# A change to a kernel

A Trainium2 kernel in raw Bass. Each change is traced through the code before it is run; then its result is given, and at the end why.

## The inputs

From the reference program:

~~~python
D_MODEL = 1024
BATCH = 1
SEQ = 1024
DEPTH = 1
DEC_BATCH = 8
DEC_SEQ = 4
PAST_LEN = 2048
PAGE_SIZE = 128
D_MIX = D_MODEL
D_A = D_MIX // 2
N_BLK_A = 8
BLK_W_A = D_A // N_BLK_A
CONV_W = 4
RG_C = 8.0
D_B = D_MIX - D_A
HEAD_DIM = 64
N_HEADS_B = D_B // HEAD_DIM
DILATED_CFG = ((128, 1), (512, 4), (2048, 16))
WIN_MAX = max(w for w, _ in DILATED_CFG)
Q_BLK = 128
ROPE_THETA = 10000.0
N_GROUPS = 4
N_EXP_PER_GROUP = 4
N_EXPERTS = N_GROUPS * N_EXP_PER_GROUP
TOP_K_INNER = 2
D_EXPERT = 512
DN_ALPHA = (2.0 * DEPTH) ** 0.25
DN_BETA = (8.0 * DEPTH) ** -0.25
LN_EPS = 1e-5
NEG_INF = -1e30
kernel_name = "hymba_rglru_dilated_hmoe_step"
F32 = jnp.float32
~~~

The reference program's inputs, by name, type and shape:

~~~text
x_prompt: float32 [1, 1024, 1024]
x_sample: float32 [8, 4, 1024]
state_conv: float32 [8, 3, 512]
state_rglru: float32 [8, 512]
cache_win_k: float32 [8, 2048, 8, 64]
cache_win_v: float32 [8, 2048, 8, 64]
c_prompt: float32 [1, 1024]
c_sample: float32 [8, 1024]
w_ada: float32 [1024, 6144]
b_ada: float32 [6144]
w_in: float32 [1024, 2560]
conv_w: float32 [4, 512]
conv_b: float32 [512]
w_rg_a: float32 [8, 64, 64]
b_rg_a: float32 [8, 64]
w_rg_x: float32 [8, 64, 64]
b_rg_x: float32 [8, 64]
rg_lambda: float32 [512]
g_norm_a: float32 [512]
g_norm_b: float32 [512]
w_out: float32 [1024, 1024]
ln1_g: float32 [1024]
ln1_b: float32 [1024]
w_router_group: float32 [1024, 4]
b_router_group: float32 [4]
w_router_expert: float32 [4, 1024, 4]
b_router_expert: float32 [4, 4]
w_exp_gate: float32 [16, 1024, 512]
w_exp_up: float32 [16, 1024, 512]
w_exp_down: float32 [16, 512, 1024]
ln2_g: float32 [1024]
ln2_b: float32 [1024]
~~~

## The kernel

This version passes the check below. Parts that the changes do not touch are left out, as marked.

~~~python
import math
from contextlib import ExitStack
import numpy as np
import concourse.bass as bass
from concourse import mybir
F32 = mybir.dt.float32
F32R = mybir.dt.float32r
I32 = mybir.dt.int32
ALU = mybir.AluOpType
ACT = mybir.ActivationFunctionType
X = mybir.AxisListType.X
P = 128
D = 1024
KD = D // P
SEQ = 1024
NT = SEQ // P
B = 8
TS = 4
NS = B * TS
TOK = SEQ + NS
DA = 512
CT = DA // P
# ... lines 23 to 26 left out
PAST = 2048
# ... lines 28 to 33 left out
NG = 4
# ... lines 35 to 41 left out
NEAR = 512
FARM = (PAST - NEAR) // 16
SKEYS = NEAR + TS * FARM + NS
# ... lines 45 to 49 left out
    def __init__(self, sem, unit=1, credit=0):
        self.sem, self.unit, self.credit = sem, unit, credit
    def at(self, events):
        value = (events + self.credit) * self.unit
        assert not isinstance(value, int) or value > 0, "no wait is needed here"
        return value
# ... lines 56 to 64 left out
    def link(self, ins):
        self.after(ins)
        self.last()
# ... lines 68 to 84 left out
def program(nc, a, out, dram):
    ctx = ExitStack()
    with ctx:
# ... lines 88 to 90 left out
        ident = sb("ident", [P, P])
        cols = sb("cols", [P, 40])
        silu = sb("silu", [P, KD, NSEQ])
        s_ring0 = [Sem(nc.alloc_semaphore(f"ring{j}"), 16) for j in range(4)]
# ... lines 95 to 144 left out
def front(nc, a, out, dram, ident, cols, silu, ga, ssq, qT, kT, v_all, at_q, at_v, s_cache):
    CV, CB, BA, BX, LM = 0, 16, 20, 24, 28
    CH = TOK // 3
    RING, RAW = 6, 2
    PIECE = 4 * P * KD
# ... lines 150 to 163 left out
    with ExitStack() as ctx:
        new_sem = block_semaphores(nc, ctx)
        sb = lambda n, s, dt=F32: ctx.enter_context(nc.sbuf_tensor(n, s, dt))
        ps = lambda n, s: ctx.enter_context(nc.psum_tensor(n, s, F32))
        place = lambda n, s, offset: nc.alloc_sbuf_tensor_at(n, s, F32, offset=offset)
        S = lambda n, unit=1: Sem(new_sem(n), unit)
# ... lines 170 to 189 left out
        tmp = place("n_tmp", [P, 2, DB], at_wa)
# ... lines 191 to 199 left out
        rows = place("rows", [40, P], at_wl + 5 * PIECE + 3072)
        mod = place("mod", [P, 2, HALF], at_wl + 3 * PIECE)
        slot = lambda i: at_q + 4 * TOK * i
# ... lines 203 to 206 left out
        sq = place("sq", [P, TOK], at_v + 2 * 4256 + 4 * TOK)
# ... lines 208 to 211 left out
        s_c = S("n_c", 16)
# ... lines 213 to 223 left out
        s_z = S("n_z")
# ... lines 225 to 231 left out
        s_mm = S("n_mm")
# ... lines 233 to 271 left out
        rows_of = lambda t: P if t < NT else NS
# ... lines 273 to 440 left out
            def squares(c):
                pe.wait_ge(s_sq.sem, s_sq.at(c + 1))
                src = sq if c < CT - 1 else sq3
                pe.wait_ge(s_z.sem, s_z.at(5))
                for t in range(NTT):
                    n = rows_of(t)
                    last = nc.tensor.matmul(psQ[0:n, t * CT + c:t * CT + c + 1], src[:, t * P:t * P + n], one[:, :], start=True, stop=True)
                last.then_inc(s_ss.sem, s_ss.unit)
# ... lines 449 to 453 left out
            def product(n):
                section, t = divmod(n, NTT)
                rows_n = rows_of(t)
                if n < 12:
                    pe.wait_ge(s_ae.sem, s_ae.at(len(EARLY) - 1 + n // 3))
                elif n - 6 < NTT:
                    pe.wait_ge(s_va.sem, s_va.at(n - 5))
                else:
                    pe.wait_ge(s_rp.sem, s_rp.at(n - 5 - NTT))
                for k in range(KD):
                    m = len(BLOCKS) + 4 * section + k // 2
                    if t == 0 and k % 2 == 0:
                        pe.wait_ge(s_wl.sem, s_wl.at(m + 1))
                    cols_w = slice((k % 2) * DB, (k % 2 + 1) * DB)
                    lh, ll = (u[:, k, t * P:t * P + rows_n] for u in (uh, ul))
                    rh, rl = (w[:, m % RING, cols_w] for w in (wh, wl))
                    dst = psA[0:rows_n, n % 6, :]
                    nc.tensor.matmul(dst, lh, rh, start=(k == 0), stop=False)
                    nc.tensor.matmul(dst, lh, rl, start=False, stop=False)
                    last = nc.tensor.matmul(dst, ll, rh, start=False, stop=(k == KD - 1))
                    if t == NT and k % 2 == 1 and k < KD - 1:
                        last.then_inc(s_pp.sem, s_pp.unit)
                last.then_inc(s_q.sem, s_q.unit)
# ... lines 477 to 705 left out
            def lower(n):
                v.wait_ge(s_wh.sem, s_wh.at(n + 1))
                nc.vector.tensor_tensor(wl[:, n % RING, :], wr[:, n % RAW, :], wh[:, n % RING, :], ALU.subtract).then_inc(s_wl.sem, s_wl.unit)
# ... lines 709 to 876 left out
def attention(nc, a, out, dram, ident, silu, qT, kT, v_all, ybT, ring0, s_ring0):
    FIRST = 2 * D // MW
    GROUPS = (NMOD * D // MW - FIRST) // QUAD
    RING = 4
    STEPS = PAIRS * NT
    PIECES = GROUPS * KD
    assert STEPS == 2 * PIECES
    HALF = 4
    with ExitStack() as ctx:
        new_sem = block_semaphores(nc, ctx)
        sb = lambda n, s, dt=F32: ctx.enter_context(nc.sbuf_tensor(n, s, dt))
        ps = lambda n, s: ctx.enter_context(nc.psum_tensor(n, s, F32))
        S = lambda n, unit=1: Sem(new_sem(n), unit)
        bias = sb("bias", [P, SEQ])
        lg = sb("lg", [P, 3, 2, SEQ])
        pT = sb("pT", [P, 2, 2, NT, P])
# ... lines 893 to 896 left out
        rden = sb("rden", [P, 2, 2])
        psS = ps("a_psS", [P, 2, 2, 512])
# ... lines 899 to 911 left out
        s_mm = S("a_mm")
# ... lines 913 to 924 left out
        s_o = S("a_o")
        s_y = S("a_y")
        block = ctx.enter_context(nc.Block())
        rows = [divmod(s, NT) for s in range(STEPS)]
# ... lines 929 to 995 left out
            def values(s):
                p, t = rows[s]
                for j in range(2):
                    pe.wait_ge(s_tc[j].sem, s_tc[j].at(chunk0[s + 1]))
                if s >= 1:
                    pe.wait_ge(s_y.sem, s_y.at(s))
                for b in range(t + 1):
                    for hh in range(2):
                        last = nc.tensor.matmul(psY[HD * hh:HD * hh + HD, 0, :], v_all[:, b, (2 * p + hh) * HD:(2 * p + hh + 1) * HD],
                                                pT[:, s % 2, hh, b, :], start=(b == 0), stop=(b == t))
                last.then_inc(s_o.sem, s_o.unit)
# ... lines 1007 to 1093 left out
        def _(act):
            def exponential(s, hh):
                t = rows[s][1]
                keys = (t + 1) * P
# ... lines 1098 to 1136 left out
def sampling(nc, a, ident, qT, kT, v_all, ya, ybT, ssq, at_v, split, ring0, s_ring0, s_wo):
    G = B // 4
    KT_ = 8
    RING = 10
    PIECES = 8 * 2 * G
    NPC = 4 * 2 * G
    NW = 4
    with ExitStack() as ctx:
        new_sem = block_semaphores(nc, ctx)
        sb = lambda n, s, dt=F32: ctx.enter_context(nc.sbuf_tensor(n, s, dt))
        ps = lambda n, s: ctx.enter_context(nc.psum_tensor(n, s, F32))
        place = lambda n, s, offset, dt=F32: nc.alloc_sbuf_tensor_at(n, s, dt, offset=offset)
        S = lambda n, unit=1: Sem(new_sem(n), unit)
        ring1 = sb("s_ring", [P, RING - 4, 4, DB])
        wo = ring0["wo"]
        yah, ybh, yal, ybl = (split[n] for n in ("yah", "ybh", "yal", "ybl"))
        sq = place("s_sqb", [P, CT, SEQ], at_v)
        kTs = sb("s_kTs", [P, 2, 4, PAIRS, P])
# ... lines 1155 to 1157 left out
        lg = sb("s_lg", [P, SKEYS])
        pT = sb("s_pT", [P, KT_ + 1, P])
        own = sb("s_own", [P, DB])
        om = sb("s_om", [P, DB])
# ... lines 1162 to 1164 left out
        rden = sb("s_rden", [P, G])
        ones = sb("s_ones", [P, P])
        half = sb("s_half", [P, NT])
        rab = sb("s_rab", [P, 2, NT])
        dg = sb("s_dg", [P, NT, P])
        psK = ps("s_psK", [P, 4, PAIRS, P])
        psS = ps("s_psS", [P, 2, 512])
        psP = ps("s_psP", [P, 4, P])
        psO = ps("s_psO", [P, DB])
        s_in = S("s_in", 16)
        s_b = S("s_b", 16)
        s_ring = [*s_ring0, *(S(f"s_r{j}", 16) for j in range(4, RING))]
        s_z = S("s_z")
# ... lines 1178 to 1180 left out
        s_ka = S("s_ka")
        s_kd = S("s_kd")
        s_sc = S("s_sc")
        s_so = S("s_so")
        s_lg = S("s_slg")
        s_pr = S("s_spr")
        s_pt = S("s_pt")
        s_pc = S("s_pc")
        s_pv = S("s_pv")
        s_o = S("s_o")
        s_r = S("s_r")
        s_om = S("s_om")
# ... lines 1193 to 1195 left out
        s_sqs = S("s_sqs")
        s_sum = S("s_sum")
        s_rab = S("s_rab")
        s_dg = S("s_dg")
        s_bc = S("s_bc")
# ... lines 1201 to 1206 stand in the diff
        keys = near + [NS]
        start = at + [SKEYS - NS]
        ROUNDS = ((0, 1, 2, 3), (4, 5, 6, 7), (8,))
        slot = lambda n: ring0["slots"][:, n % RING, :, :] if n % RING < 4 else ring1[:, n % RING - 4, :, :]
        k_piece = lambda g, h, c: 8 * g + 4 * h + c
        v_piece = lambda g, h, c: NPC + 8 * g + 4 * h + c
        def consumed(n):
            kind, rest = divmod(n, NPC)
            g, h, c = rest // 8, rest // 4 % 2, rest % 4
# ... lines 1216 to 1243 stand in the diff
            for i in range(NW):
                sp.dma_start(wo[:, i, :], w[:, CT + i, :]).then_inc(s_wo[i].sem, s_wo[i].unit)
        @block.gpsimd
        def _(pool):
            nc.gpsimd.memset(qz[:, :, :, :], 0.0).then_inc(s_z.sem, s_z.unit)
            nc.gpsimd.memset(half[:, :], -0.5).then_inc(s_z.sem, s_z.unit)
# ... lines 1250 to 1255 left out
        def _(pe):
# ... lines 1257 to 1283 left out
            def own_scores(g):
                pe.wait_ge(s_own.sem, s_own.at(1))
                lo = SKEYS - NS
                for p in range(PAIRS):
                    for c in range(4):
                        last = nc.tensor.matmul(psS[NS * c:NS * (c + 1), 1, lo - 512:SKEYS - 512], qz[:, 4 * g + c, p, :], kown[:, p, :],
                                                start=(p == 0), stop=(p == PAIRS - 1))
# ... lines 1291 to 1310 stand in the diff
                            if i % 4 == 0:
                                pe.wait_ge(s_ring[piece % RING].sem, s_ring[piece % RING].at(piece // RING + 1))
# ... lines 1313 to 1323 stand in the diff
                pe.wait_ge(s_lg.sem, s_lg.at(G))
                if g >= 1:
                    pe.wait_ge(s_yy.sem, s_yy.at(g))
                for p in range(PAIRS):
                    last = nc.tensor.matmul(psS[:, 0, p * NS:(p + 1) * NS], om[:, p * P:(p + 1) * P], sel[:, g, :], start=True, stop=True)
                last.then_inc(s_y.sem, s_y.unit)
# ... lines 1330 to 1350 stand in the diff
                    broadcast(0, (psO[:, :], psP[:, :, :].rearrange("p t m -> p (t m)")))
                if KT_ + 2 <= u <= KT_ + 4:
# ... lines 1353 to 1365 stand in the diff
            def evict(u):
                n = near[u % KT_]
# ... lines 1368 to 1370 left out
                nc.scalar.copy(kTs[:, u % 2, 0:2, :, 0:n], psK[:, 0:2, :, 0:n]).then_inc(s_ka.sem, s_ka.unit)
            def upper(x, c):
                act.wait_ge(s_ma.sem, s_ma.at(2 * CT * x + 2 * c + 2))
                if x == 0 and c == 0:
                    act.wait_ge(s_q.sem, s_q.at(1))
# ... lines 1376 to 1384 stand in the diff
                    upper(0, u - 7)
                if u == KT_ + 1:
                    act.wait_ge(s_lg.sem, s_lg.at(1))
                    nc.scalar.activation(lg[:, :], lg[:, :], ACT.Exp, scale=-1.0, bias=mn[:, 0:1], accum_out=den[:, 0:1]).then_inc(s_pr.sem, s_pr.unit)
# ... lines 1389 to 1401 stand in the diff
            def evict(u):
                n = near[u % KT_]
# ... lines 1404 to 1406 left out
                nc.vector.tensor_copy(kTs[:, u % 2, 2:4, :, 0:n], psK[:, 2:4, :, 0:n]).then_inc(s_kd.sem, s_kd.unit)
            def mask(g):
                v.wait_ge(s_so.sem, s_so.at(g + 1))
# ... lines 1410 to 1412 left out
                nc.vector.tensor_tensor_reduce(
                    out=lg[:, :], in0=psS[:, :, :].rearrange("p a n -> p (a n)")[:, 0:SKEYS], in1=bias[:, :],
# ... lines 1415 to 1433 stand in the diff
                if x >= 1:
                    v.wait_ge(s_bc.sem, s_bc.at(x))
                nc.vector.tensor_tensor(dg[:, :, :], ident[:, :].unsqueeze(1).to_broadcast([P, NT, P]),
                                        rab[:, x, :].unsqueeze(2).to_broadcast([P, NT, P]), ALU.mult).then_inc(s_dg.sem, s_dg.unit)
            def scale(x, c, parts):
                v.wait_ge(s_bc.sem, s_bc.at(x + 1))
                if x == 1:
                    v.wait_ge(s_sq.sem, s_sq.at(CT))
                y = (ya, ybT)[x]
                for j, p in enumerate(parts):
                    nc.vector.tensor_tensor(y[:, c, 512 * j:512 * (j + 1)], y[:, c, 512 * j:512 * (j + 1)], p, ALU.mult).then_inc(s_ma.sem, s_ma.unit)
            def lower(x, c):
                v.wait_ge(s_hi.sem, s_hi.at(CT * x + c + 1))
                src, hi, dst = ((ya, yah, yal), (ybT, ybh, ybl))[x]
                nc.vector.tensor_tensor(dst[:, c, 0:SEQ], src[:, c, 0:SEQ], hi[:, c, 0:SEQ], ALU.subtract)
            def weigh(g):
                nc.vector.reciprocal(rden[:, g:g + 1], den[:, g:g + 1]).then_inc(s_r.sem, s_r.unit)
                v.wait_ge(s_r.sem, s_r.at(g + 1))
                v.wait_ge(s_o.sem, s_o.at(g + 1))
# ... lines 1453 to 1459 stand in the diff
                src = psS[:, 0, 0:PAIRS * NS].rearrange("p (c n) -> p c n", c=PAIRS)
                if g == 0:
                    nc.vector.tensor_copy(ybT[:, :, SEQ:TOK], src).then_inc(s_yy.sem, s_yy.unit)
# ... lines 1463 to 1466 left out
            for p in range(PAIRS):
                for hh in range(2):
                    part = slice(64 * hh, 64 * hh + 64)
# ... lines 1470 to 1474 left out
            first = [psO[:, :], psP[:, :, :].rearrange("p t m -> p (t m)")]
            for u in range(KT_ * G):
                evict(u)
                if u == 1:
                    diagonal(0)
# ... lines 1480 to 1485 stand in the diff
                if u == KT_ + 2:
# ... lines 1487 to 1502 stand in the diff
def mixing(nc, a, out, dram, ident, cols, ya, ybT, ssq, logits, at_v, split, ring0, s_wo):
    GA = 32
    NTT = NT + 1
    NL = NG + NE
    with ExitStack() as ctx:
        new_sem = block_semaphores(nc, ctx)
        sb = lambda n, s, dt=F32: ctx.enter_context(nc.sbuf_tensor(n, s, dt))
        ps = lambda n, s: ctx.enter_context(nc.psum_tensor(n, s, F32))
        place = lambda n, s, offset, dt=F32: nc.alloc_sbuf_tensor_at(n, s, dt, offset=offset)
        S = lambda n, unit=1: Sem(new_sem(n), unit)
# ... lines 1513 to 1516 left out
        rest = sb("x_wo_rest", [P, KD // 2, D])
        wo = lambda i: ring0["wo"][:, i, :] if i < KD // 2 else rest[:, i - KD // 2, :]
        wol = place("x_wol", [P, KD, D], at_w, F32R)
        yah, ybh, yal, ybl = (split[n] for n in ("yah", "ybh", "yal", "ybl"))
        woh = sb("x_woh", [P, KD, D], F32R)
        u2 = place("x_u2", [P, 2, D], at_v)
# ... lines 1523 to 1526 left out
        mods = {k: sb(f"x_{k}", [P, D]) for k in names}
        modq = {k: sb(f"xs_{k}", [NS, D]) for k in names}
        lng = sb("x_lng", [P, D])
        lnb = sb("x_lnb", [P, D])
# ... lines 1531 to 1535 left out
        ones = place("x_ones", [NS, P], at_v + 16 * D + 512)
        sqs = place("x_sqs", [P, CT, NS], at_v + 16 * D + 1024)
        rq = sb("x_rq", [NS, 2])
        dq = place("x_dq", [NS, 2, NS], at_v + 16 * D + 1536)
        half = sb("x_half", [NS, 2])
        eps = sb("x_eps", [P, 1])
        col = sb("x_col", [P, 5, NTT])
        psA = ps("x_psA", [P, 2, 2, 512])
        psU = ps("x_psU", [P, KD, P])
        psL = ps("x_psL", [P, 512])
# ... lines 1546 to 1551 stand in the diff
        s_sqs = S("x_sqs")
        s_ss = S("x_ss")
# ... lines 1554 to 1556 left out
        s_mq = S("x_mq")
        s_wh = S("x_wh")
        s_wl = S("x_wl")
        s_yh = S("x_yh")
# ... lines 1561 to 1563 left out
        s_mm = S("x_mm")
        s_zg = S("x_zg")
        s_z = S("x_z")
        s_ch = new_sem("x_ch")
# ... lines 1568 to 1572 left out
        s_n = S("x_n")
        s_gain = S("x_gain")
        s_x1 = S("x_x1")
        s_u2 = S("x_u2")
        s_ut = S("x_ut")
# ... lines 1578 to 1581 left out
        s_lo = S("x_lo")
        s_o1 = [S(f"x_o1{p}", 16) for p in range(2)]
# ... lines 1584 to 1590 stand in the diff
        sample = slice(SEQ, TOK)
        SUM, NM, SS, RS, NB = range(5)
        one_of = lambda i, t: col[0:rows_of(t), i, t:t + 1]
        @block.sync
        def _(sp):
# ... lines 1596 to 1598 left out
            def load(t):
                if t >= 2:
                    sp.wait_ge(s_z.sem, s_z.at(t - 1))
                sp.dma_start(xt[0:rows_of(t), t % 2, :], xp[t * P:(t + 1) * P, :] if t < NT else xsm).then_inc(s_x[t % 2].sem, s_x[t % 2].unit)
            def store(t):
                n = rows_of(t)
                sp.wait_ge(s_x1.sem, s_x1.at(t + 1))
                sp.dma_start(dram["x1"][t * P:t * P + n, :], x1[0:n, t % 2, :]).then_inc(s_o1[t % 2].sem, s_o1[t % 2].unit)
                sp.wait_ge(s_u2.sem, s_u2.at(t + 1))
# ... lines 1608 to 1620 stand in the diff
            for g in range(NG):
# ... lines 1622 to 1627 stand in the diff
                store(t)
            for s in (s_o1, s_o2):
# ... lines 1630 to 1632 left out
        def _(pool):
# ... lines 1634 to 1636 left out
            nc.gpsimd.memset(wr[:, :, :], 0.0).then_inc(s_z0.sem, s_z0.unit)
            nc.gpsimd.memset(ones[:, :], 1.0).then_inc(s_z0.sem, s_z0.unit)
# ... lines 1639 to 1648 stand in the diff
                pool.wait_ge(s_gain.sem, s_gain.at(t + 1))
                nc.gpsimd.tensor_tensor(x1[0:n, par, :], x1[0:n, par, :], lnb[0:n, :], ALU.add).then_inc(s_x1.sem, s_x1.unit)
        @block.vector
        def _(v):
# ... lines 1653 to 1663 left out
            def sample_diagonal():
                v.wait_ge(s_rab.sem, s_rab.at(1))
                nc.vector.tensor_tensor(dq[:, :, :], ident[0:NS, 0:NS].unsqueeze(1).to_broadcast([NS, 2, NS]),
                                        rq[:, :].unsqueeze(2).to_broadcast([NS, 2, NS]), ALU.mult).then_inc(s_dq.sem, s_dq.unit)
            def sample_rows():
                v.wait_ge(s_bq.sem, s_bq.at(1))
                v.wait_ge(s_sq.sem, s_sq.at(1))
# ... lines 1671 to 1676 stand in the diff
            def selector():
# ... lines 1678 to 1694 stand in the diff
                nc.vector.tensor_tensor(zt, psA[0:n, par, :, :].rearrange("p a n -> p (a n)"), m["gt1"][0:n, :], ALU.mult).then_inc(s_zg.sem, s_zg.unit)
                v.wait_ge(s_zg.sem, s_zg.at(t + 1))
                v.wait_ge(s_x[par].sem, s_x[par].at(t // 2 + 1))
                nc.vector.scalar_tensor_tensor(out=zt, in0=xt[0:n, par, :], scalar=ALPHA, in1=zt, op0=ALU.mult, op1=ALU.add,
                                               accum_out=one_of(SUM, t)).then_inc(s_z.sem, s_z.unit)
# ... lines 1700 to 1707 left out
            def modulate(t):
                n, par = rows_of(t), t % 2
                m = mods if t < NT else modq
                v.wait_ge(s_n.sem, s_n.at(t + 1))
                if t >= 2:
                    v.wait_ge(s_o2[par].sem, s_o2[par].at(t // 2))
                    v.wait_ge(s_ut.sem, s_ut.at(t - 1))
                st.link(nc.vector.tensor_tensor(u2[0:n, par, :], z[0:n, par, :], m["sc2"][0:n, :], ALU.mult))
# ... lines 1716 to 1721 stand in the diff
            for i in range(KD):
# ... lines 1723 to 1725 left out
                if i == 3:
# ... lines 1727 to 1743 stand in the diff
        def _(act):
            def upper_w(i):
                k = FEATURES[i]
                act.wait_ge(s_w[i].sem, s_w[i].at(1))
                nc.scalar.activation(woh[:, i, :], wo(i), ACT.Copy, scale=cols[:, GA + k:GA + k + 1]).then_inc(s_wh.sem, s_wh.unit)
# ... lines 1749 to 1754 left out
            def normalize(t):
                zt = z[0:rows_of(t), t % 2, :]
                act.wait_ge(s_nb.sem, s_nb.at(t + 1))
                nc.scalar.activation(zt, zt, ACT.Identity, scale=one_of(RS, t), bias=one_of(NB, t)).then_inc(s_n.sem, s_n.unit)
            def turned_u(t):
                n = rows_of(t)
                act.wait_ge(s_ut.sem, s_ut.at(t + 1))
                if t >= 1:
                    act.wait_ge(s_l.sem, s_l.at(t))
                nc.scalar.copy(u2T[:, :, 0:n], psU[:, :, 0:n]).then_inc(s_ue.sem, s_ue.unit)
            def partial(t):
# ... lines 1766 to 1769 left out
                nc.scalar.copy(lt[:, 0:n], psL[:, 0:n]).then_inc(s_lt.sem, s_lt.unit)
            act.wait_ge(s_e.sem, s_e.at(1))
# ... lines 1772 to 1785 stand in the diff
            partial(NT)
        @block.tensor
        def _(pe):
            def squares():
                pe.wait_ge(s_sq.sem, s_sq.at(1))
                pe.wait_ge(s_z0.sem, s_z0.at(5))
                for c in range(CT):
                    last = nc.tensor.matmul(psR[0:NS, 0:1], sqs[:, c, :], one[:, :], start=(c == 0), stop=(c == CT - 1))
                last.then_inc(s_sqs.sem, s_sqs.unit)
# ... lines 1795 to 1807 stand in the diff
                    for left, right in ((hi, woh), (hi, wol), (lo, woh)):
# ... lines 1809 to 1815 stand in the diff
                if t >= 1:
                    pe.wait_ge(s_ue.sem, s_ue.at(t))
                for k in range(KD):
                    last = nc.tensor.transpose(psU[:, k, 0:n], u2[0:n, t % 2, k * P:(k + 1) * P], ident[0:n, 0:n])
                last.then_inc(s_ut.sem, s_ut.unit)
            def router(t):
                n = rows_of(t)
                pe.wait_ge(s_c.sem, s_c.at(NC))
                pe.wait_ge(s_ue.sem, s_ue.at(t + 1))
                if t >= 1:
                    pe.wait_ge(s_lt.sem, s_lt.at(t))
                for k in range(KD):
                    j = k % 4
                    last = nc.tensor.matmul(psL[32 * j:32 * (j + 1), 0:n], wr[:, k, :], u2T[:, k, 0:n], start=(k < 4), stop=(k >= 4))
                last.then_inc(s_l.sem, s_l.unit)
            def gather(t):
                n = rows_of(t)
                pe.wait_ge(s_lt.sem, s_lt.at(t + 1))
                pe.wait_ge(s_sel.sem, s_sel.at(1))
                if t >= 1:
                    pe.wait_ge(s_lo.sem, s_lo.at(t))
                else:
                    pe.wait_ge(s_mq.sem, s_mq.at(2))
# ... lines 1839 to 1855 stand in the diff
    NTT = NT + 1
    with ExitStack() as ctx:
        new_sem = block_semaphores(nc, ctx)
        sb = lambda n, s, dt=F32: ctx.enter_context(nc.sbuf_tensor(n, s, dt))
        ps = lambda n, s: ctx.enter_context(nc.psum_tensor(n, s, F32))
        S = lambda n, unit=1, credit=0: Sem(new_sem(n), unit, credit)
        ranks = sb("ranks", [P, 4])
        valid = sb("valid", [P, NTT])
        before = sb("before", [P, P])
        ones = sb("ones_r", [P, P])
# ... lines 1866 to 1893 left out
        slot = sb("slot_f", [P, 2, NTT])
# ... lines 1895 to 1904 left out
        s_z = S("o_z", 16)
# ... lines 1906 to 1927 left out
        def _(pool):
# ... lines 1929 to 1932 left out
            for t in range(NTT):
                rows = P if t < NT else NS
# ... lines 1935 to 2013 left out
            nc.vector.tensor_copy(route["slot"][:, :, :], slot[:, :, :]).then_inc(s_slot.sem, s_slot.unit)
# ... lines 2015 to 2026 left out
def experts(nc, a, out, dram, ident, route, ew):
    with ExitStack() as ctx:
        new_sem = block_semaphores(nc, ctx)
        sb = lambda n, s, dt=F32: ctx.enter_context(nc.sbuf_tensor(n, s, dt))
        ps = lambda n, s: ctx.enter_context(nc.psum_tensor(n, s, F32))
        S = lambda n, unit=1, credit=0: Sem(new_sem(n), unit, credit)
# ... lines 2033 to 2071 left out
        s_o = [S(f"e_o{p}", 16, 1) for p in range(2)]
# ... lines 2073 to 2272 left out
            def product(dst, left, right, first, last):
                nc.tensor.matmul(dst, left[H_], right[H_], start=first, stop=False)
                nc.tensor.matmul(dst, left[L_], right[H_], start=False, stop=False)
                return nc.tensor.matmul(dst, left[H_], right[L_], start=False, stop=last)
# ... lines 2277 to 2334 left out
def finish(nc, a, out, dram, ident, route, s_cache=None, cached=0):
# ... lines 2336 to 2338 left out
    with ExitStack() as ctx:
        new_sem = block_semaphores(nc, ctx)
        sb = lambda n, s, dt=F32: ctx.enter_context(nc.sbuf_tensor(n, s, dt))
        ps = lambda n, s: ctx.enter_context(nc.psum_tensor(n, s, F32))
        S = lambda n, unit=1: Sem(new_sem(n), unit)
        gt = sb("f_gt", [P, D])
        gq = sb("f_gq", [NS, D])
        lng = sb("f_lng", [P, D])
        lnb = sb("f_lnb", [P, D])
# ... lines 2348 to 2355 left out
        s_gt = S("f_gt", 16)
        s_gq = S("f_gq", 16)
        s_lg = S("f_lng", 16)
# ... lines 2359 to 2366 left out
        s_z = S("f_z")
# ... lines 2368 to 2372 left out
        s_n = S("f_n")
        s_g = S("f_g")
        s_o = S("f_o")
        s_out = S("f_out", 16)
        modrow = dram["mod"]
        block = ctx.enter_context(nc.Block())
        rows_of = lambda t: P if t < NT else NS
# ... lines 2380 to 2407 left out
                        in_offset=bass.IndirectOffsetOnAxis(ap=route["slot"][0:n, k, t:t + 1], axis=0)).then_inc(s_y[t].sem, s_y[t].unit)
# ... lines 2409 to 2480 left out
            def normalize(t):
                zt = z[0:rows_of(t), t % LAG, :]
                act.wait_ge(s_nb.sem, s_nb.at(t + 1))
                nc.scalar.activation(zt, zt, ACT.Identity, scale=one(RS, t), bias=one(NB, t)).then_inc(s_n.sem, s_n.unit)
# ... lines 2485 to 2518 left out
        own = n[None, :] // TS == 4 * g + c[:, None]
# ... lines 2520 to 2546 left out
def kernel(**inputs):
# ... lines 2548 to 2554 left out
    dram = {n: nc.dram_tensor(f"scratch_{n}", s, F32, kind="Internal").ap() for n, s in _SCRATCH}
# ... lines 2556 to 2558 left out
~~~

## The check

Each version is built for the chip and then run in the instruction-level simulator with its race detector on. The run must end, and the outputs must be finite and agree with the reference within bounds. A version can fail by a data race, a semaphore race, a deadlock, NaN or inf, wrong values, a read of memory that it has not written, or a refusal by the build. The simulator fills memory that was never written with NaN and refuses most reads of bytes that still belong to an earlier tile. The race detector takes semaphore waits and drains, with what follows from them, as order. Queue order serves between TensorE's matmuls and transposes, except in the row-tile case below; on another engine it does not order a compute instruction's write after an earlier compute instruction's read, whatever the distance. It also counts as data races, when nothing orders them, two engines on one PSUM bank and 32-partition quadrant, reads included; two matmuls from different row tiles of one tiling mode into one bank and quadrant; and two Pool instructions in which different Q7 cores both read or both write the same 16 partitions, the cores being counted from each operand's start partition. A wait on an engine's compute instruction covers its earlier compute instructions. Most reads of SBUF or PSUM bytes last written under another tensor's name are refused, padding included.

## Change 1, to the kernel above

~~~diff
--- before.py
+++ after.py
@@ -1201,6 +1201,10 @@
         s_ma = S("s_ma")
         s_hi = S("s_hi")
         s_ch = new_sem("s_ch")
+        SQ = SKEYS - 512
+        turn_to = ([psP, psP, psP], [psP, psK[:, 2, :, :], psK[:, 3, :, :]])
+        weights = (pT, kTs[:, 0, :, :, :].rearrange("p c a n -> p (c a) n"))
+        total = (psO[:, :], psS[:, 1, :])
         block = ctx.enter_context(nc.Block())
         near = [P] * 4 + [FARM] * 4
         at = [0, P, 2 * P, 3 * P] + [NEAR + FARM * i for i in range(4)]
@@ -1216,28 +1220,25 @@
             if kind == 0:
                 return s_tp, 2 * (8 * g + 4 * h + 3) + c // 2 + 1
             return s_pv, 2 * g + h + 1
+        def rows_of(n):
+            kind, rest = divmod(n, NPC)
+            return a[("cache_win_k", "cache_win_v")[kind]][4 * (rest // 8) + rest % 4].rearrange("s h d -> s (h d)")
         @block.sync
         def _(sp):
             sp.dma_start(bias[:, :], a["k_sbias"][:, 0, :]).then_inc(s_b.sem, s_b.unit)
-            def load(n):
-                kind, rest = divmod(n, NPC)
-                g, h, c = rest // 8, rest // 4 % 2, rest % 4
+            def near_load(n):
                 if n >= RING:
                     s, value = consumed(n - RING)
                     sp.wait_ge(s.sem, s.at(value))
-                rows = a[("cache_win_k", "cache_win_v")[kind]][4 * g + c].rearrange("s h d -> s (h d)")
-                if h == 0:
-                    sp.dma_start(slot(n), rows[PAST - NEAR:PAST, :].rearrange("(p i) n -> p i n", i=4)).then_inc(s_ring[n % RING].sem, s_ring[n % RING].unit)
-                else:
-                    sp.dma_start(slot(n)[0:FARM], rows[0:PAST - NEAR, :].rearrange("(m i) n -> m i n", i=16)[:, 0:4, :]).then_inc(s_ring[n % RING].sem, s_ring[n % RING].unit)
-            for n in range(4, PIECES):
-                if n == 6:
+                sp.dma_start(slot(n), rows_of(n)[PAST - NEAR:PAST, :].rearrange("(p i) n -> p i n", i=4)).then_inc(s_ring[n % RING].sem, s_ring[n % RING].unit)
+            for n in (*range(8, 12), *range(16, 20), *range(24, 28)):
+                if n == 10:
                     sp.dma_start(own[:, :], a["k_own"]).then_inc(s_in.sem, s_in.unit)
                     sp.dma_start(sel[:, :, :], a["k_sel"]).then_inc(s_in.sem, s_in.unit)
-                if n == 17:
+                if n == 18:
                     sp.wait_ge(s_lg.sem, s_lg.at(1))
                     sp.dma_start(bias[:, :], a["k_sbias"][:, 1, :]).then_inc(s_b.sem, s_b.unit)
-                load(n)
+                near_load(n)
             s, value = consumed(v_piece(0, 1, 3))
             sp.wait_ge(s.sem, s.at(value))
             w = a["w_out"].rearrange("(k p) n -> p k n", p=P)
@@ -1291,20 +1292,24 @@
                 last.then_inc(s_so.sem, s_so.unit)
             def turn_weights(g, r):
                 pe.wait_ge(s_pr.sem, s_pr.at(g + 1))
-                if r >= 1 or g >= 1:
-                    pe.wait_ge(s_pc.sem, s_pc.at(3 * g + r))
                 if g == 0 and r == 0:
                     pe.wait_ge(s_ma.sem, s_ma.at(8))
-                if g == 1 and r == 0:
-                    pe.wait_ge(s_sum.sem, s_sum.at(2))
+                elif g == 0:
+                    pe.wait_ge(s_pc.sem, s_pc.at(r))
+                elif r == 0:
+                    pe.wait_ge(s_pc.sem, s_pc.at(3))
+                else:
+                    pe.wait_ge(s_ka.sem, s_ka.at(KT_ * G))
+                    pe.wait_ge(s_kd.sem, s_kd.at(KT_ * G))
                 for j, i in enumerate(ROUNDS[r]):
-                    last = nc.tensor.transpose(psP[0:keys[i], j, :], lg[:, start[i]:start[i] + keys[i]], ident[:, :])
+                    last = nc.tensor.transpose(turn_to[g][r][0:keys[i], j, :], lg[:, start[i]:start[i] + keys[i]], ident[:, :])
                 last.then_inc(s_pt.sem, s_pt.unit)
-            def values(g):
-                pe.wait_ge(s_pc.sem, s_pc.at(3 * g + 3))
-                if g >= 1:
-                    pe.wait_ge(s_om.sem, s_om.at(g))
-                for i in range(KT_ + 1):
+            def values(g, part):
+                if part == 0:
+                    pe.wait_ge(s_pc.sem, s_pc.at(3 * g + 3))
+                    if g >= 1:
+                        pe.wait_ge(s_lg.sem, s_lg.at(2))
+                for i in range(4) if part == 0 else range(4, KT_ + 1):
                     for c in range(4):
                         if i < KT_:
                             piece = v_piece(g, i // 4, c)
@@ -1313,11 +1318,12 @@
                             rhs = slot(piece)[0:keys[i], i % 4, :]
                         else:
                             rhs = v_all[0:NS, NT, :]
-                        last = nc.tensor.matmul(psO[NS * c:NS * (c + 1), :], pT[0:keys[i], i, NS * c:NS * (c + 1)], rhs,
+                        last = nc.tensor.matmul(total[g][NS * c:NS * (c + 1), :], weights[g][0:keys[i], i, NS * c:NS * (c + 1)], rhs,
                                                 start=(i == 0), stop=(i == KT_))
                     if i % 4 == 3:
                         last.then_inc(s_pv.sem, s_pv.unit)
-                last.then_inc(s_o.sem, s_o.unit)
+                if part == 1:
+                    last.then_inc(s_o.sem, s_o.unit)
             def select(g):
                 pe.wait_ge(s_om.sem, s_om.at(g + 1))
                 pe.wait_ge(s_in.sem, s_in.at(2))
@@ -1330,21 +1336,26 @@
             def broadcast(x, dst):
                 pe.wait_ge(s_dg.sem, s_dg.at(x + 1))
                 pe.wait_ge(s_z.sem, s_z.at(3))
+                if x == 1:
+                    pe.wait_ge(s_ka.sem, s_ka.at(KT_ * G))
+                    pe.wait_ge(s_kd.sem, s_kd.at(KT_ * G))
                 for j, d in enumerate(dst):
                     last = nc.tensor.matmul(d, ones[:, :], dg[:, 4 * j:4 * j + 4, :].rearrange("p t m -> p (t m)"), start=True, stop=True)
                 last.then_inc(s_bc.sem, s_bc.unit)
-            def squares():
+            def squares(t):
                 pe.wait_ge(s_sq.sem, s_sq.at(CT))
-                pe.wait_ge(s_pc.sem, s_pc.at(3))
-                for t in range(NT):
+                pe.wait_ge(s_z.sem, s_z.at(3))
+                for t in (t, t + 1):
                     for c in range(CT):
-                        last = nc.tensor.matmul(psP[:, 0, t:t + 1], sq[:, c, t * P:(t + 1) * P], ones[:, 0:1], start=(c == 0), stop=(c == CT - 1))
+                        last = nc.tensor.matmul(psS[:, 1, SQ + t:SQ + t + 1], sq[:, c, t * P:(t + 1) * P], ones[:, 0:1], start=(c == 0), stop=(c == CT - 1))
                 last.then_inc(s_sqs.sem, s_sqs.unit)
             for u in range(KT_ * G):
                 turn(u, 0)
                 turn(u, 1)
                 if u >= 1:
                     scores(u - 1)
+                if 4 <= u < KT_:
+                    squares(2 * (u - 4))
                 if u == KT_:
                     own_scores(0)
                 if u == 3:
@@ -1353,13 +1364,14 @@
                     turn_weights(0, u - KT_ - 2)
             scores(KT_ * G - 1)
             own_scores(1)
-            squares()
-            values(0)
+            broadcast(1, [psK[:, j, :, :].rearrange("p t m -> p (t m)") for j in range(2)])
+            values(0, 0)
             for r in range(3):
                 turn_weights(1, r)
+            values(0, 1)
+            values(1, 0)
             select(0)
-            broadcast(1, [psK[:, j, :, :].rearrange("p t m -> p (t m)") for j in range(2)])
-            values(1)
+            values(1, 1)
             select(1)
         @block.scalar
         def _(act):
@@ -1376,9 +1388,19 @@
                     act.wait_ge(s_own.sem, s_own.at(1))
                 src, dst = ((ya, yah), (ybT, ybh))[x]
                 nc.scalar.copy(dst[:, c, 0:SEQ], src[:, c, 0:SEQ]).then_inc(s_hi.sem, s_hi.unit)
+            def far_load(n):
+                if n >= RING:
+                    s, value = consumed(n - RING)
+                    act.wait_ge(s.sem, s.at(value))
+                nc.scalar.dma_start(slot(n)[0:FARM], rows_of(n)[0:PAST - NEAR, :].rearrange("(m i) n -> m i n", i=16)[:, 0:4, :]).then_inc(s_ring[n % RING].sem, s_ring[n % RING].unit)
+            for n in range(4, 8):
+                far_load(n)
             nc.scalar.copy(kown[:, :, :], kT[:, :, SEQ:TOK]).then_inc(s_own.sem, s_own.unit)
             for u in range(KT_ * G):
                 evict(u)
+                if u == KT_:
+                    for n in range(12, 16):
+                        far_load(n)
                 if u < CT:
                     nc.scalar.activation(sq[:, u, :], ybT[:, u, 0:SEQ], ACT.Square).then_inc(s_sq.sem, s_sq.unit)
                 if 7 <= u < 7 + CT:
@@ -1389,13 +1411,18 @@
                 if u == KT_ + 3:
                     act.wait_ge(s_pt.sem, s_pt.at(2))
                     nc.scalar.copy(pT[0:FARM, 4:8, :], psP[0:FARM, :, :]).then_inc(s_pc.sem, s_pc.unit)
+            for n in range(20, 24):
+                far_load(n)
             act.wait_ge(s_lg.sem, s_lg.at(2))
             nc.scalar.activation(lg[:, :], lg[:, :], ACT.Exp, scale=-1.0, bias=mn[:, 1:2], accum_out=den[:, 1:2]).then_inc(s_pr.sem, s_pr.unit)
             act.wait_ge(s_pt.sem, s_pt.at(5))
-            act.wait_ge(s_o.sem, s_o.at(1))
-            nc.scalar.copy(pT[0:FARM, 4:8, :], psP[0:FARM, :, :]).then_inc(s_pc.sem, s_pc.unit)
+            nc.scalar.copy(weights[1][0:FARM, 4:8, :], turn_to[1][1][0:FARM, :, :]).then_inc(s_pc.sem, s_pc.unit)
+            for n in range(28, 30):
+                far_load(n)
             for c in range(CT):
                 upper(1, c)
+            for n in range(30, 32):
+                far_load(n)
         @block.vector
         def _(v):
             st = Steps(v, s_ch)
@@ -1415,19 +1442,17 @@
                     scale=-0.125, scalar=3e38, op0=ALU.add, op1=ALU.min, accum_out=mn[:, g:g + 1]).then_inc(s_lg.sem, s_lg.unit)
             def turned(g, r):
                 v.wait_ge(s_pt.sem, s_pt.at(3 * g + r + 1))
-                if g >= 1:
-                    v.wait_ge(s_o.sem, s_o.at(g))
                 if r == 0:
-                    nc.vector.tensor_copy(pT[:, 0:4, :], psP[:, :, :]).then_inc(s_pc.sem, s_pc.unit)
+                    nc.vector.tensor_copy(weights[g][:, 0:4, :], turn_to[g][0][:, 0:4, :]).then_inc(s_pc.sem, s_pc.unit)
                 else:
-                    v.wait_ge(s_pc.sem, s_pc.at(3 * g + 2))
-                    nc.vector.tensor_copy(pT[0:NS, 8, :], psP[0:NS, 0, :]).then_inc(s_pc.sem, s_pc.unit)
+                    nc.vector.tensor_copy(weights[g][0:NS, 8, :], turn_to[g][2][0:NS, 0, :]).then_inc(s_pc.sem, s_pc.unit)
             def row_sums(x):
                 if x == 0:
                     st.link(nc.vector.tensor_reduce(rab[:, 0, :], ssq[:, 0:NT, :], X, ALU.add))
                 else:
-                    v.wait_ge(s_sqs.sem, s_sqs.at(1))
-                    st.link(nc.vector.tensor_copy(rab[:, 1, :], psP[:, 0, 0:NT]))
+                    v.wait_ge(s_sqs.sem, s_sqs.at(4))
+                    v.wait_ge(s_so.sem, s_so.at(1))
+                    st.link(nc.vector.tensor_copy(rab[:, 1, :], psS[:, 1, SQ:SQ + NT]))
                 nc.vector.tensor_scalar(rab[:, x, :], rab[:, x, :], 1.0 / DA, EPS, ALU.mult, ALU.add).then_inc(s_sum.sem, s_sum.unit)
             def diagonal(x):
                 v.wait_ge(s_rab.sem, s_rab.at(x + 1))
@@ -1453,7 +1478,7 @@
                 v.wait_ge(s_in.sem, s_in.at(2))
                 if g >= 1:
                     v.wait_ge(s_y.sem, s_y.at(g))
-                nc.vector.scalar_tensor_tensor(out=om[:, :], in0=psO[:, :], scalar=rden[:, g:g + 1], in1=own[:, :],
+                nc.vector.scalar_tensor_tensor(out=om[:, :], in0=total[g], scalar=rden[:, g:g + 1], in1=own[:, :],
                                                op0=ALU.mult, op1=ALU.mult).then_inc(s_om.sem, s_om.unit)
             def add(g):
                 v.wait_ge(s_y.sem, s_y.at(g + 1))
@@ -1480,6 +1505,7 @@
                 if 4 <= u < 4 + CT:
                     scale(0, u - 4, first)
                 if u == KT_:
+                    row_sums(1)
                     mask(0)
                 if KT_ + 1 <= u < KT_ + 1 + CT:
                     lower(0, u - KT_ - 1)
@@ -1487,16 +1513,18 @@
                     turned(0, 0)
                 if u == KT_ + 4:
                     turned(0, 2)
+                if u == KT_ + 5:
+                    diagonal(1)
             mask(1)
-            row_sums(1)
-            diagonal(1)
-            weigh(0)
+            for c in range(CT):
+                scale(1, c, [psK[:, j, :, :].rearrange("p t m -> p (t m)") for j in range(2)])
             turned(1, 0)
             turned(1, 2)
+            weigh(0)
+            for c in range(2):
+                lower(1, c)
             add(0)
-            for c in range(CT):
-                scale(1, c, [psK[:, j, :, :].rearrange("p t m -> p (t m)") for j in range(2)])
-            for c in range(CT):
+            for c in range(2, CT):
                 lower(1, c)
             weigh(1)
             add(1)
@@ -1546,6 +1574,9 @@
         psR = ps("x_psR", [P, 512])
         s_w = [*s_wo, *(S(f"x_w{i}", 16) for i in range(CT, KD))]
         s_c = S("x_c", 16)
+        s_g = [S(f"x_g{i}", 16) for i in range(4)]
+        s_gt = S("x_gt", 16)
+        s_cq = S("x_cq", 16)
         s_x = [S(f"x_xt{p}", 16) for p in range(2)]
         s_z0 = S("x_z0")
         s_sq = S("x_sq")
@@ -1584,7 +1615,7 @@
         s_o2 = [S(f"x_o2{p}", 16) for p in range(2)]
         block = ctx.enter_context(nc.Block())
         modrow = dram["mod"]
-        NC = 9 + 3 * (1 + B)
+        NC = 4 + NG - 1
         FEATURES = list(range(CT, KD)) + list(range(CT))
         rows_of = lambda t: P if t < NT else NS
         cols_of = lambda t: slice(t * P, t * P + rows_of(t))
@@ -1608,13 +1639,13 @@
                 sp.dma_start(dram["u2"][t * P:t * P + n, :], u2[0:n, t % 2, :]).then_inc(s_o2[t % 2].sem, s_o2[t % 2].unit)
             for i in range(CT, KD):
                 sp.dma_start(wo(i), w[:, FEATURES[i], :]).then_inc(s_w[i].sem, s_w[i].unit)
+            prompt_mod = lambda k: modrow[0:1, names[k] * D:(names[k] + 1) * D].to_broadcast([P, D])
+            sp.dma_start(mods["sc2"][:, :], prompt_mod("sc2")).then_inc(s_g[0].sem, s_g[0].unit)
+            sp.dma_start(lnb[:, :], a["ln1_b"].rearrange("(o n) -> o n", o=1).to_broadcast([P, D])).then_inc(s_g[1].sem, s_g[1].unit)
+            sp.dma_start(mods["sh2"][:, :], prompt_mod("sh2")).then_inc(s_g[2].sem, s_g[2].unit)
+            sp.dma_start(lng[:, :], a["ln1_g"].rearrange("(o n) -> o n", o=1).to_broadcast([P, D])).then_inc(s_g[3].sem, s_g[3].unit)
+            sp.dma_start(mods["gt1"][:, :], prompt_mod("gt1")).then_inc(s_gt.sem, s_gt.unit)
             load(0)
-            sp.dma_start(lng[:, :], a["ln1_g"].rearrange("(o n) -> o n", o=1).to_broadcast([P, D])).then_inc(s_c.sem, s_c.unit)
-            sp.dma_start(lnb[:, :], a["ln1_b"].rearrange("(o n) -> o n", o=1).to_broadcast([P, D])).then_inc(s_c.sem, s_c.unit)
-            for k, j in names.items():
-                sp.dma_start(mods[k][:, :], modrow[0:1, j * D:(j + 1) * D].to_broadcast([P, D])).then_inc(s_c.sem, s_c.unit)
-                for b in range(B):
-                    sp.dma_start(modq[k][TS * b:TS * (b + 1), :], modrow[1 + b:2 + b, j * D:(j + 1) * D].to_broadcast([TS, D])).then_inc(s_c.sem, s_c.unit)
             load(1)
             sp.wait_ge(s_z0.sem, s_z0.at(4))
             sp.dma_start(wr[:, :, 0:NG], a["w_router_group"].rearrange("(k p) g -> p k g", p=P)).then_inc(s_c.sem, s_c.unit)
@@ -1622,6 +1653,9 @@
                 sp.dma_start(wr[:, :, NG + 4 * g:NG + 4 * g + 4], a["w_router_expert"][g].rearrange("(k p) e -> p k e", p=P)).then_inc(s_c.sem, s_c.unit)
             sp.dma_start(br[:, 0:NG], a["b_router_group"].rearrange("(o n) -> o n", o=1).to_broadcast([P, NG])).then_inc(s_c.sem, s_c.unit)
             sp.dma_start(br[:, NG:], a["b_router_expert"].rearrange("(o g) e -> o (g e)", o=1).to_broadcast([P, NE])).then_inc(s_c.sem, s_c.unit)
+            for k, j in names.items():
+                for b in range(B):
+                    sp.dma_start(modq[k][TS * b:TS * (b + 1), :], modrow[1 + b:2 + b, j * D:(j + 1) * D].to_broadcast([TS, D])).then_inc(s_cq.sem, s_cq.unit)
             for t in range(NTT):
                 if t + 2 < NTT:
                     load(t + 2)
@@ -1639,10 +1673,11 @@
             pool.wait_ge(s_ss.sem, s_ss.at(1))
             pool.wait_ge(s_z0.sem, s_z0.at(5))
             nc.gpsimd.tensor_tensor(rq[:, :], rq[:, :], half[:, :], ALU.pow).then_inc(s_rab.sem, s_rab.unit)
-            pool.wait_ge(s_c.sem, s_c.at(NC))
+            for i in (1, 3):
+                pool.wait_ge(s_g[i].sem, s_g[i].at(1))
             for t in range(NTT):
                 n, par = rows_of(t), t % 2
-                pool.wait_ge(s_n.sem, s_n.at(t + 1))
+                pool.wait_ge(s_u2.sem, s_u2.at(t + 1))
                 if t >= 2:
                     pool.wait_ge(s_o1[par].sem, s_o1[par].at(t // 2))
                 nc.gpsimd.tensor_tensor(x1[0:n, par, :], z[0:n, par, :], lng[0:n, :], ALU.mult).then_inc(s_gain.sem, s_gain.unit)
@@ -1671,6 +1706,7 @@
                 for x, y in enumerate((ya, ybT)):
                     r = psR[:, 64 + x * NS:64 + (x + 1) * NS].unsqueeze(1).to_broadcast([P, CT, NS])
                     nc.vector.tensor_tensor(y[:, :, sample], y[:, :, sample], r, ALU.mult).then_inc(s_mq.sem, s_mq.unit)
+            def sample_lower():
                 for x, (src, hi, dst) in enumerate(((ya, yah, yal), (ybT, ybh, ybl))):
                     v.wait_ge(s_yh.sem, s_yh.at(x + 1))
                     nc.vector.tensor_tensor(dst[:, :, sample], src[:, :, sample], hi[:, :, sample], ALU.subtract).then_inc(s_yl.sem, s_yl.unit)
@@ -1678,17 +1714,26 @@
                 st.link(nc.vector.tensor_tensor(sel[:, :], ident[:, 0:NL], ident[:, 32:32 + NL], ALU.add))
                 st.link(nc.vector.tensor_tensor(sel[:, :], sel[:, :], ident[:, 64:64 + NL], ALU.add))
                 nc.vector.tensor_tensor(sel[:, :], sel[:, :], ident[:, 96:96 + NL], ALU.add).then_inc(s_sel.sem, s_sel.unit)
-            def gains(m, rows):
-                sc, sh, tmp = m["sc2"][:, :], m["sh2"][:, :], u2[0:rows, 1, :]
-                st.link(nc.vector.tensor_scalar(sc, sc, 1.0, None, ALU.add))
-                st.link(nc.vector.tensor_tensor(tmp, sc, lnb[0:rows, :], ALU.mult))
+            def gains(m, rows, tmp):
+                sc, sh = m["sc2"][:, :], m["sh2"][:, :]
+                if m is mods:
+                    v.wait_ge(s_g[0].sem, s_g[0].at(1))
+                    v.wait_ge(s_g[1].sem, s_g[1].at(1))
+                else:
+                    v.wait_ge(s_cq.sem, s_cq.at(3 * B))
+                st.link(nc.vector.scalar_tensor_tensor(out=tmp, in0=sc, scalar=1.0, in1=lnb[0:rows, :], op0=ALU.add, op1=ALU.mult))
+                if m is mods:
+                    v.wait_ge(s_g[2].sem, s_g[2].at(1))
+                    v.wait_ge(s_g[3].sem, s_g[3].at(1))
                 st.link(nc.vector.tensor_tensor(sh, sh, tmp, ALU.add))
-                st.link(nc.vector.tensor_tensor(sc, sc, lng[0:rows, :], ALU.mult))
+                st.link(nc.vector.scalar_tensor_tensor(out=sc, in0=sc, scalar=1.0, in1=lng[0:rows, :], op0=ALU.add, op1=ALU.mult))
             def residual(t):
                 n, par = rows_of(t), t % 2
                 m = mods if t < NT else modq
                 zt = z[0:n, par, :]
                 v.wait_ge(s_mm.sem, s_mm.at(t + 1))
+                if t == 0:
+                    v.wait_ge(s_gt.sem, s_gt.at(1))
                 if t >= 2:
                     v.wait_ge(s_gain.sem, s_gain.at(t - 1))
                     v.wait_ge(s_u2.sem, s_u2.at(t - 1))
@@ -1716,6 +1761,8 @@
                 nc.vector.tensor_tensor(u2[0:n, par, :], u2[0:n, par, :], m["sh2"][0:n, :], ALU.add).then_inc(s_u2.sem, s_u2.unit)
             def route(t):
                 n = rows_of(t)
+                if t == 0:
+                    v.wait_ge(s_c.sem, s_c.at(NC))
                 v.wait_ge(s_r.sem, s_r.at(t + 1))
                 nc.vector.tensor_tensor(logits[0:n, t, :], psR[0:n, 32:32 + NL], br[0:n, :], ALU.add).then_inc(s_lo.sem, s_lo.unit)
             nc.vector.memset(eps[:, :], EPS).then_inc(s_e.sem, s_e.unit)
@@ -1727,17 +1774,22 @@
                     sample_sums()
                 if i == 5:
                     sample_diagonal()
-            sample_rows()
-            v.wait_ge(s_c.sem, s_c.at(NC))
-            gains(mods, P)
+            gains(mods, P, u2[0:P, 1, :])
             for t in range(NTT):
                 residual(t)
-                if t >= 2:
-                    route(t - 2)
+                if t == 1:
+                    sample_rows()
+                if t == 2:
+                    sample_lower()
+                if t >= 3:
+                    route(t - 3)
                 offset(t)
-                if t == 1:
-                    gains(modq, NS)
+                if t == 3:
+                    v.wait_ge(s_o2[1].sem, s_o2[1].at(1))
+                    v.wait_ge(s_ut.sem, s_ut.at(2))
+                    gains(modq, NS, u2[0:NS, 1, :])
                 modulate(t)
+            route(NT - 2)
             route(NT - 1)
             route(NT)
         @block.scalar
@@ -1772,14 +1824,17 @@
             nc.scalar.activation(sqs[:, :, :], ybT[:, :, sample], ACT.Square).then_inc(s_sq.sem, s_sq.unit)
             for i in range(KD):
                 upper_w(i)
-            for x, (src, dst) in enumerate(((ya, yah), (ybT, ybh))):
-                act.wait_ge(s_mq.sem, s_mq.at(x + 1))
-                nc.scalar.copy(dst[:, :, sample], src[:, :, sample]).then_inc(s_yh.sem, s_yh.unit)
             for t in range(NTT):
+                if t == NT:
+                    turned_u(t - 1)
                 deviation(t)
-                if t >= 1:
+                normalize(t)
+                if t == 1:
+                    for x, (src, dst) in enumerate(((ya, yah), (ybT, ybh))):
+                        act.wait_ge(s_mq.sem, s_mq.at(x + 1))
+                        nc.scalar.copy(dst[:, :, sample], src[:, :, sample]).then_inc(s_yh.sem, s_yh.unit)
+                if 1 <= t < NT:
                     turned_u(t - 1)
-                normalize(t)
                 if t >= 1:
                     partial(t - 1)
             turned_u(NT)
@@ -1795,13 +1850,14 @@
             def broadcast():
                 pe.wait_ge(s_dq.sem, s_dq.at(1))
                 nc.tensor.matmul(psR[:, 64:64 + 2 * NS], ones[:, :], dq[:, :, :].rearrange("p x m -> p (x m)"), start=True, stop=True).then_inc(s_bq.sem, s_bq.unit)
-            def product(t):
+            def product(t, part):
                 n = rows_of(t)
-                if t >= 2:
+                if t >= 2 and part == 0:
                     pe.wait_ge(s_zg.sem, s_zg.at(t - 1))
                 if t == NT:
                     pe.wait_ge(s_yl.sem, s_yl.at(2))
-                for i, k in enumerate(FEATURES):
+                for i in range(part * KD // 2, (part + 1) * KD // 2):
+                    k = FEATURES[i]
                     if t == 0:
                         pe.wait_ge(s_wl.sem, s_wl.at(i + 1))
                     hi, lo = (ybh, ybl) if k >= CT else (yah, yal)
@@ -1809,7 +1865,8 @@
                         for j in range(2):
                             last = nc.tensor.matmul(psA[0:n, t % 2, j, :], left[:, k % CT, cols_of(t)], right[:, i, j * 512:(j + 1) * 512],
                                                     start=(i == 0 and left is hi and right is woh), stop=(i == KD - 1 and left is lo))
-                last.then_inc(s_mm.sem, s_mm.unit)
+                if part == 1:
+                    last.then_inc(s_mm.sem, s_mm.unit)
             def turn_u(t):
                 n = rows_of(t)
                 pe.wait_ge(s_u2.sem, s_u2.at(t + 1))
@@ -1839,17 +1896,21 @@
                 nc.tensor.matmul(psR[0:n, 32:32 + NL], lt[:, 0:n], sel[:, :], start=True, stop=True).then_inc(s_r.sem, s_r.unit)
             squares()
             for t in range(NTT):
-                product(t)
-                if t == 0:
+                product(t, 0)
+                if t == 1:
                     broadcast()
-                if t >= 1:
-                    turn_u(t - 1)
+                if t >= 3:
+                    gather(t - 3)
                 if t >= 2:
-                    gather(t - 2)
-                if t >= 1:
-                    router(t - 1)
+                    turn_u(t - 2)
+                product(t, 1)
+                if t >= 2:
+                    router(t - 2)
+            gather(NT - 2)
+            turn_u(NT - 1)
+            router(NT - 1)
+            gather(NT - 1)
             turn_u(NT)
-            gather(NT - 1)
             router(NT)
             gather(NT)
 def routing(nc, a, out, dram, ident, logits, route, ew):
~~~

### Trace

1. Hunks in order.
   - Sampling setup: `SQ = SKEYS - 512` = 928 − 512 = 416; `turn_to`, `weights`, `total` give group 1 its own banks (psK banks 2 and 3, psS bank 1) and kTs slot 0.
   - Loads: near pieces stay on sync, far pieces move to the scalar queue.
   - `turn_weights`, `values(g, part)`: new waits and destinations.
   - `broadcast(1)`, `squares(t)`: moved; row sums go to psS bank 1, columns 416–423.
   - PE, scalar and vector orders of sampling change.
   - Mixing: `s_g`, `s_gt`, `s_cq` split `s_c`, NC = 7; pool waits on `s_u2`; `gains` rewritten; sample work moved; `product(t, part)`, turns, routers and gathers delayed.

2. Row sums. Do they collide with scores in psS bank 1? `squares` runs at u = 4..7, each four-matmul column group contiguous on PE, between calls of `scores`. A `start` clears written-bits of the bank, not data, so finished sums survive. `own_scores` writes bank 1 columns 384–415. The reader waits `s_sqs.at(4)` and `s_so.at(1)`, so PE is past own_scores(0). `sq` is covered by `s_sq.at(CT)`, `ones` by `s_z.at(3)`. The copy precedes mask(0) on the vector queue, so `s_lg` covers it. The waits at the top of `scores` are left out, but its reuse of psS already needed mask(0).

3. Diagonal and broadcast. diagonal(1) at u = 13 waits `s_rab.at(2)` and `s_bc.at(1)`. broadcast(1) writes psK banks 0 and 1 after `s_ka` and `s_kd` reach 16, that is after both evictions of u = 15. Vector `scale(1, c)` waits `s_bc.at(2)`. Transposes (1,1) and (1,2) land in banks 2 and 3, apart from what vector is reading; both sit behind the same 16s.

4. The `s_pc` wait inside `turned(g, 2)` is gone. Can increments be mistaken? For g = 0: transposes 1 and 2 wait `s_pc` 1 and 2, so `s_pt` = 3 implies two increments. For g = 1: vector, scalar, vector increment from 3 to 6, the scalar one unordered against vector's. The only wait in that range is `s_pc.at(6)` in values(1, 0), which needs all three; the wait on 3 needs only g = 0's. No ambiguous wait.

5. Weights in kTs. `kTs[:, 0]` rearranges to [128, 16, 128]; indices 0–8 are used. Its last reader is scores(14), on PE before transpose (1,0), whose `s_pt` = 4 vector awaits. The scalar copy awaits 5. Values reads 128, 96 and 32 partitions, all written under the name s_kTs. The old `s_o` waits protected pT, which group 1 no longer writes.

6. Totals. values(0) fills psO; scale(0)'s reads of psO end before `s_ma.at(8)`, awaited in turn_weights(0, 0). values(1) fills psS bank 1 after `s_lg.at(2)`. Between values(1,0) and values(1,1), select(0) writes psS bank 0, so the open group keeps its bits. weigh(1) waits `s_o.at(2)`, and add(0) reads bank 0 only.

7. Ring counts. Sync: n = 10 waits `s_tp` 7; n = 16 waits 16; n = 18 waits 23; n = 24 waits 32; n = 26 waits `s_pv` 1. Scalar: 4–7 need none; 12–15 after evict(8) need at most 15; 20–23 after evict(15) need 24 or 31; 28–29 need `s_pv` 1, 30–31 need 2. Every slot's loads are separated by PE consumption, so two queues cannot mix on one semaphore. w_out waits `s_pv` 2, while pieces 30 and 31 sit in slots 0 and 1. Does wo overlap those? The layout is not printed; the earlier version issued pieces 30 and 31 before w_out and waited only `s_pv` 2, with consumption at 4, so it already needed wo apart from slots 0 and 1.

8. Cycle test at the sampling tail. Scalar: exp needs mask(1); the copy needs `s_pt` 5, behind values(0,0) with pieces 16–19 loaded by sync. values(0,1) needs 20–23, issued before exp. Far 28–29 need `s_pv` 1; upper(1, c) needs scale(1, c), which needs broadcast(1), already issued by PE; then 30–31 need `s_pv` 2 from values(0,1). Vector: scale, turned(1,0), turned(1,2), weigh(0) with `s_o` 1, lower with `s_hi`, then add(0) with `s_y` 1. Everything moves. Placement of ybh and ybl is left out.

9. Mixing loads. `s_c`: one group, four expert and two bias DMAs = 7 = NC. `s_cq`: 3·8 = 24 = 3B. mods: sc2 and lnb awaited through `s_g[0]`, `s_g[1]`; sh2 and lng through 2 and 3; gt1 at residual(0) through `s_gt`. modq's gt1 at t = 8 is covered by the 24 at t = 3. br is covered in route(0), wr in the router, pool's lng and lnb by 1 and 3.

10. Algebra of `gains`: tmp = (sc+1)·lnb, sh += tmp, sc = (sc+1)·lng, each linked: the earlier values. The tmp for modq at t = 3 is u2 slot 1; it waits `s_o2[1].at(1)` (store 1) and `s_ut.at(2)` (turn_u(1), issued by PE at t = 3 before product(3,1)). Both readers are done.

11. Pool now waits `s_u2`(t+1). Vector's modulate waited `s_n`(t+1), so normalization is inherited; `s_gain` still guards z two tiles on.

12. psR. broadcast at PE t = 1 follows `s_dq`; sample_rows at vector t = 1 waits `s_bq`; gather(0) at PE t = 3 waits `s_mq.at(2)`. Sample copies on scalar at t = 1 follow normalize(1), sample_lower at vector t = 2 waits `s_yh`, and product(8) waits `s_yl.at(2)`.

13. Split product. product(t,0) opens psA banks t%2; broadcast, gather and turn_u write psR and psU, leaving those bits alone. Start is at i = 0, stop at i = 7; `s_mm` rises once per t.

14. Mixing order, middle trip t = 5: PE product(5,0) needs zg(3); gather(2) needs partial(2), on scalar at t = 3, and route(1), on vector at t = 4; turn_u(3) needs modulate(3); router(3) needs turned_u(3), on scalar at t = 4. Vector residual(5) follows product(5,1), then route(2). No loop.
   Last trip: gather(6) needs route(5), vector t = 8 after residual(8). turn_u(7) then frees scalar's turned_u(7), deviation(8), offset(8), normalize(8); router(7) frees partial(7); route(6) after modulate(8) frees gather(7); then turn_u(8), router(8), gather(8). Routes 0–5 run in the loop, 6, 7, 8 after it: nine.

15. Does deviation(8), now after turned_u(7), overwrite something still read? Its body is left out; nothing printed shows that it does.

16. Weighing. Every printed new sharing has a wait, and both tails drain. The riskiest new access is group 1's values in psS bank 1 and weights in kTs slot 0, closed by `s_lg.at(2)` and by `s_pc.at(3 * g + 3)` = 6 with `s_pt`. What remains is the hidden bodies of deviation and the split tensors' placement. The forecast is a pass.

Verdict before the run: it passes the check (chance of passing: 79 in 100).

### Result

The version passed the check. It also gave the right result on a Trainium2 chip.

## Why change 1 passed

A near version failed with a data race:

~~~text
RaceCondition: Single-core race (core 0)
WRITE(x_tmpq_6295) without proper synchronization with prior op READ(ybl_5126) which is PE instruction #3195, but this WRITE is only synchronized with PE instructions through #3181.
Prior Instruction I-7091 :  PE Matmult out=[dt.float32@x_psA_set+512:[[2048, 128], [1, 512]]] in=[dt.float32r@x_woh_set+512:[[8192, 128], [1, 512]], dt.float32r@ybl_5126_set+512:[[4224, 128], [1, 128]]] start_tensor_calc=False stop_tensor_calc=False tile_size=(128, 128) tile_position=(0, 0) 
[cut]
~~~

From that version to this one:

~~~diff
--- before.py
+++ after.py
@@ -1567,5 +1567,4 @@
         dq = place("x_dq", [NS, 2, NS], at_v + 16 * D + 1536)
         half = sb("x_half", [NS, 2])
-        tmp_q = place("x_tmpq", [NS, D], at_v + 16 * D + 2048)
         eps = sb("x_eps", [P, 1])
         col = sb("x_col", [P, 5, NTT])
@@ -1783,9 +1782,11 @@
                 if t == 2:
                     sample_lower()
-                if t == 3:
-                    gains(modq, NS, tmp_q[:, :])
                 if t >= 3:
                     route(t - 3)
                 offset(t)
+                if t == 3:
+                    v.wait_ge(s_o2[1].sem, s_o2[1].at(1))
+                    v.wait_ge(s_ut.sem, s_ut.at(2))
+                    gains(modq, NS, u2[0:NS, 1, :])
                 modulate(t)
             route(NT - 2)
~~~

The easiest place to break is the scratch for the sample rows' `gains`. Those rows need a temporary in the middle of the tile loop, while PE is still reading the split operands.

The near version put it in `x_tmpq`, and the message says that this write met an unordered PE read of `ybl`. Before that write, vector had waited only through `residual(3)`, that is `s_mm.at(4)`, the end of `product(3, 1)`. The blamed read likely belongs to `product(4, 0)`: it uses psA slot 0, feature 0, j = 1. The count fits: after #3181 come eight router matmuls, and then the sixth matmul of the next product is #3195. At that place no wait on the increments that PE already makes would do: PE's next increment after `product(4, 0)` is that of `gather(1)`, which waits for `route(0)`, and vector issues `route(0)` after the write.

The passing version uses `u2[0:NS, 1, :]`. Its two outside readers at that point are tile 1's store and `turn_u(1)`. They are closed by `v.wait_ge(s_o2[1].sem, s_o2[1].at(1))` and `v.wait_ge(s_ut.sem, s_ut.at(2))`. `turn_u(1)` is issued before `product(3, 1)`, so the wait on `s_ut` adds no cycle, and `modulate(3)` makes both waits in any case.

The deciding rule is the check's: another engine's read must be ordered before a write by waits or drains. The overlap itself comes from the message, since the layout is not printed.

The trace in hindsight. The forecast was right. Step 10 decided it: it names u2 slot 1, the wait for store 1 and the wait for `turn_u(1)`, which are the lines that differ from the near version. Step 16 ranked the group 1 values and weights as riskiest instead; steps 5 and 6 close those.

The recounts hold: ring waits 7, 16, 23, 32 and `s_pv` 1; NC = 7; 24 on `s_cq`; nine routes.

Step 7's relation between wo and the ring slots, step 8's placement of ybh and ybl, and step 15's body of `deviation` rested on left-out lines. The pass settles these for the simulator's check; the separate chip run gave the right result.

To carry over. When a change moves a computation into the middle of a loop and gives it scratch, list who still reads those bytes on later trips; reuse a buffer whose readers are already finished and wait for each of them, as with the store and the transpose here.
